# A change to a kernel

A Trainium2 kernel in raw Bass. Each change is traced through the code before it is run; then its result is given, and at the end why.

## The inputs

From the reference program:

~~~python
D_MODEL = 1024
BATCH = 1
SEQ = 256
DEPTH = 2
N_A_LAYERS = DEPTH // 2
N_B_LAYERS = DEPTH - N_A_LAYERS
HG_HEADS = 8
HG_DK = D_MODEL // HG_HEADS
HG_DV = D_MODEL // HG_HEADS
HG_KEY = HG_HEADS * HG_DK
HG_VAL = HG_HEADS * HG_DV
HG_CHUNK = 64
ATT_HEADS = 8
ATT_HD = D_MODEL // ATT_HEADS
ATT_SCALE = ATT_HD ** -0.5
MOBA_BLOCK = 256
MOBA_TOPK = 3
Q_CHUNK = 16
NUM_BUCKETS = 32
MAX_DISTANCE = 1024
N_GROUPS = 4
EXPERTS_PER_GROUP = 8
N_EXPERTS = N_GROUPS * EXPERTS_PER_GROUP
EXPERT_TOPK = 2
EXPERT_FF = D_MODEL // 2
ROW_BLOCK = 128
EPS = 1e-6
kernel_name = 'hgrn2_moba_yoco_hmoe'
_drawn_inputs = setup_inputs
def setup_inputs(seed: int = 0) -> dict:
    key = jax.random.key(seed)
    ks = jax.random.split(key, 24)
    def nrm(k, shape, scale):
        return jax.random.normal(k, shape, jnp.float32) * scale
    res = (2.0 * DEPTH) ** -0.5
    return {
        'x': nrm(ks[0], (BATCH, SEQ, D_MODEL), 1.0),
        'mix_norm': 1.0 + nrm(ks[1], (DEPTH, D_MODEL), 0.05),
        'ffn_norm': 1.0 + nrm(ks[2], (DEPTH, D_MODEL), 0.05),
        'hg_w_in': nrm(ks[3], (N_A_LAYERS, D_MODEL, 2 * HG_KEY + 2 * HG_VAL), D_MODEL ** -0.5),
        'hg_lb': nrm(ks[4], (N_A_LAYERS + 1, HG_KEY), 0.5),
        'hg_o_norm': 1.0 + nrm(ks[5], (N_A_LAYERS, HG_DV), 0.05),
        'hg_w_out': nrm(ks[6], (N_A_LAYERS, HG_VAL, D_MODEL), HG_VAL ** -0.5 * res),
        'kv_norm': 1.0 + nrm(ks[7], (D_MODEL,), 0.05),
        'w_kv': nrm(ks[8], (D_MODEL, 2 * ATT_HEADS * ATT_HD), D_MODEL ** -0.5),
        'k_norm': 1.0 + nrm(ks[9], (ATT_HD,), 0.05),
        'att_w_q': nrm(ks[10], (N_B_LAYERS, D_MODEL, ATT_HEADS * ATT_HD), D_MODEL ** -0.5),
        'q_norm': 1.0 + nrm(ks[11], (N_B_LAYERS, ATT_HD), 0.05),
        'att_w_o': nrm(ks[12], (N_B_LAYERS, ATT_HEADS * ATT_HD, D_MODEL), (ATT_HEADS * ATT_HD) ** -0.5 * res),
        'rel_bias': nrm(ks[13], (NUM_BUCKETS, ATT_HEADS), 0.5),
        'moe_w_group': nrm(ks[14], (DEPTH, D_MODEL, N_GROUPS), D_MODEL ** -0.5),
        'moe_b_group': nrm(ks[15], (DEPTH, N_GROUPS), 0.01),
        'moe_w_expert': nrm(ks[16], (DEPTH, D_MODEL, N_EXPERTS), D_MODEL ** -0.5),
        'moe_b_expert': nrm(ks[17], (DEPTH, N_EXPERTS), 0.01),
        'moe_w_in': nrm(ks[18], (DEPTH, N_EXPERTS, D_MODEL, 2 * EXPERT_FF), D_MODEL ** -0.5),
        'moe_w_out': nrm(ks[19], (DEPTH, N_EXPERTS, EXPERT_FF, D_MODEL), EXPERT_FF ** -0.5 * res),
    }
def setup_inputs(seed=0):
    import zlib
    import numpy as np
    out = dict(_drawn_inputs(seed))
    spreads = {}
    factors = {'kv_norm': 4.582,
     'k_norm': 8.0,
     'q_norm': 5.829,
     'moe_b_group': 6.703,
     'moe_b_expert': 5.332}
    for name, (base, spread) in spreads.items():
        noise = np.random.default_rng([zlib.crc32(name.encode()), seed]).standard_normal(out[name].shape)
        drawn = base * np.exp(spread * noise) if base else spread * noise
        out[name] = __import__('jax').numpy.asarray(drawn.astype(out[name].dtype))
    for name, factor in factors.items():
        out[name] = (out[name] * factor).astype(out[name].dtype)
    return out
~~~

## The kernel

This version passes the check below. Parts that the changes do not touch are left out, as marked.

~~~python
import concourse.bass as bass
from concourse import mybir
from contextlib import ExitStack
FP32 = mybir.dt.float32
I32 = mybir.dt.int32
U8 = mybir.dt.uint8
ALU = mybir.AluOpType
ACT = mybir.ActivationFunctionType
AX = mybir.AxisListType
P = 128
T = 256
TT = T // P
D = 1024
KD = D // P
H = 8
LEVELS = 7
NG, EG = 4, 8
E = NG * EG
FF = 512
KF = FF // P
# ... lines 21 to 23 left out
BLK = 32
CAP = 32
# ... lines 26 to 34 stand in the diff
MAXPASS = T // CAP
MIX0, MOE0 = 0, 10
MIX1 = MOE0 + QC * QUADS - EXTRAS
MOE1 = MIX1 + 8
MOE = [MOE0, MOE1]
# ... lines 40 to 45 stand in the diff
LATE = SMALL + 204 + 2 * KD * (NG + E) + P
(POW_MIX0, _, POW_O, _, _, _, POW_FFN0, _, POW_MIX1, _, POW_K, _, POW_Q, _, POW_FFN1, _) = range(1, 17)
def build(nc, x, hg_w_in, hg_w_out, w_kv, att_w_q, att_w_o, rel_bias, moe_w_in, moe_w_out, c_turned, c_rows, c_first, c_late, c_masks, c_bucket, c_future, out):
    with ExitStack() as ctx:
        def sb(name, shape, dt=FP32):
            return ctx.enter_context(nc.sbuf_tensor(name, shape, dt))
        def sem(name):
            return ctx.enter_context(nc.semaphore(name))
        ctx.enter_context(nc.allow_non_contiguous_dma(reason="small vectors spread over partitions"))
        ps = ctx.enter_context(nc.psum_tensor("ps", [P, 8, 512], FP32))
        bias_dram = nc.dram_tensor("bias_scratch", (H, P * (NR + 1)), FP32, kind="Internal").ap()
        ring = sb("ring", [P, RING, 4096])
        xs = sb("xs", [P, TT, D])
        first = sb("first", [P, FIRST])
        late = sb("late", [P, LATE])
# ... lines 61 to 67 stand in the diff
        wrow = first[:, P + 5 * KD:P + 7 * KD].rearrange("p (l k) -> p l k", k=KD)
        lbl = first[:, P + 7 * KD:FIRST].rearrange("p (a h) -> p a h", h=H)
# ... lines 70 to 85 left out
        def region(i, k=1):
            return work[:, i:i + k, :].rearrange("p r n -> p (r n)")
# ... lines 88 to 111 left out
        bias = region(7).rearrange("p (h s) -> p h s", s=T)
# ... lines 113 to 116 left out
        x_rows = xs[:].rearrange("p a (k q) -> p a k q", k=KD)
        x_out = region(6).rearrange("p (a n) -> p a n", n=D)
# ... lines 119 to 122 left out
        hid = region(1)[:, 1536:2048]
        hid_rows = hid.rearrange("p (k q) -> p q k", k=KF)
        hidT = region(5)[:, 1408:1920].rearrange("p (k s) -> p k s", s=P)
        pickr = region(5)[:, 0:256].rearrange("p (a e s) -> p a e s", a=TT, s=BLK)
        pick = region(5)[:, 640:896].rearrange("p (a e s) -> p a e s", a=TT, s=BLK)
        pickw = region(5)[:, 896:1152].rearrange("p (a e s) -> p a e s", a=TT, s=BLK)
        spread = region(5)[:, 1152:1408]
# ... lines 130 to 145 left out
        rbw = region(6)[0:32, 1024:1032]
# ... lines 147 to 168 stand in the diff
        nt_done = sem("normed_transposed")
# ... lines 170 to 172 left out
        lev_done, upd_ready, pred_done = sem("level_done"), sem("level_operands"), sem("level_scores")
# ... lines 174 to 177 left out
        rb_done, rb_ready = sem("bias_row_done"), sem("bias_row_ready")
# ... lines 179 to 185 stand in the diff
        rows_done = sem("first_rows_done")
        up_done, exp_done, silu_ready, hid_ready = (
            sem(n) for n in ("up_done", "silu_tanh", "silu_ready", "hidden_ready"))
# ... lines 189 to 194 stand in the diff
        sc_done, mx_ready, ex_done, pn_ready = (sem(n) for n in ("scores_done", "max_ready", "probs_exp",
                                                                 "probs_ready"))
        pt_done, pT_ready, pv_done = sem("probs_transposed"), sem("probT_ready"), sem("pv_done")
# ... lines 198 to 206 stand in the diff
        def in_extra(r, it):
# ... lines 208 to 210 left out
        def last_quad(it, u):
            return is_int(it, ITERS - 1) and u == UN - 1
# ... lines 213 to 222 left out
        def down_view(c):
            return c.rearrange("p (k n) -> p k n", n=D)
        def rows_view(c):
            return c.rearrange("p (k n) -> p k n", n=2 * FF)
        def rows_of(w, half):
            return w[half * 512:(half + 1) * 512, :].rearrange("(p k) n -> p k n", k=KD // 2)
        def down_rows(w):
            return w.rearrange("(p k) n -> p k n", k=KF)
        def tile_half(lhs, a, j):
            return lhs[:, 4 * j:4 * j + 4, a * P:(a + 1) * P]
        def quarter(c, j, half):
            return rows_view(chunk(c + j))[:, :, half * 512:(half + 1) * 512]
# ... lines 235 to 246 left out
        def is_int(v, n):
            return type(v) is int and v == n
        block = ctx.enter_context(nc.Block())
        @block.sync
        def _(sp):
# ... lines 252 to 261 left out
            def read(c):
                if c >= MIX1:
                    return ((kq_done, 7), (kq_done, 7), (kq_done, 14), (kq_done, 14), (av_done, 1), (av_done, 4),
                            (pr_done, 13), (pr_done, 14))[c - MIX1]
                if c >= MOE0:
                    return expert_read(0, c - MOE0 + EXTRAS)
                return ((f_done, 2), (f_done, 4), (q_done, 7), (q_done, 7), (vg_done, 3), (vg_done, 4), (vg_done, 6),
                        (vg_done, 8), (pr_done, 6), (pr_done, 7))[c]
            def load(c, dst, src):
                if c >= RING:
                    sp.wait_ge(*read(c - RING))
                sp.dma_start(dst, src).then_inc(loaded[c % RING], 16)
# ... lines 274 to 280 stand in the diff
# ... lines 281 to 300 left out
            for i, ks in enumerate((slice(0, 2), slice(2, 4), slice(4, KD))):
                sp.dma_start(up_view(MIX0)[:, ks, :], f_cols[:, ks, :])\
                  .then_inc(part_in[i] if i < 2 else loaded[MIX0 % RING], 16)
            load(MIX0 + 1, up_view(1), cols(hg_w_in[0], 3))
# ... lines 305 to 311 stand in the diff
            sp.wait_ge(nt_done, 4)
            sp.wait_ge(ms_ready, 2)
            sp.dma_start(xs[:], c_rows.rearrange("(a p) n -> p a n", p=P)).then_inc(x_natural, 16)
            for j in range(2):
                load(MIX0 + 8 + j, rows_view(chunk(MIX0 + 8 + j)), row_half(hg_w_out[0], j))
            def expert_chunk(layer, j, e, copy, c):
                if j < 2:
                    copy(rows_view(c), rows_of(moe_w_in[layer, e], j))
                else:
# ... lines 321 to 336 stand in the diff
                        if r == RING + EXTRAS:
                            load_freed(r)
                        return
                    expert_chunk(layer, r % QC // GRP, it * (GRP * UN) + (GRP * (r // QC) + r % GRP),
                                 lambda dst, src: load_expert(layer, r, dst, src, it), home(layer, r, it))
# ... lines 342 to 348 stand in the diff
# ... lines 349 to 352 left out
                def load_last_up(it):
                    r = QC * UN - 2 * GRP
                    for part in range(2):
                        ks = slice(part * (KD // 4), (part + 1) * (KD // 4))
                        for x in range(GRP):
                            c = ring_chunk(layer, r + x, it)
                            if not part:
                                sp.wait_ge(*expert_read(layer, r + x - RING, it))
                            sp.dma_start(rows_view(chunk(c))[:, ks, :], rows_of(moe_w_in[layer, E - GRP + x], 1)[:, ks, :])\
# ... lines 362 to 376 stand in the diff
                sp.wait_ge(nblk_ready, layer + 1)
                n = sp.value_load(nblk[0:1, layer:layer + 1], min_val=1, max_val=MAXPASS)
                with sp.If(n > 1):
                    sp.wait_ge(down_done, 2 * ((layer + 1) * QUADS - UN))
                    with sp.Fori(1, n) as b:
                        with sp.Fori(0, QUADS) as q:
                            v = b * QUADS + q - (QUADS - 1)
                            sp.wait_ge(s["x"], v)
# ... lines 385 to 414 stand in the diff
# ... lines 415 to 428 left out
            def roots(i, n):
                for a in range(TT):
# ... lines 431 to 447 stand in the diff
        @block.scalar
        def _(act):
# ... lines 450 to 464 left out
            for hp in range(4):
                part = f_all[:, hp * 512:(hp + 1) * 512]
                if hp < 2:
                    act.wait_ge(f_scaled, hp + 1)
# ... lines 469 to 474 stand in the diff
# ... lines 475 to 520 left out
            def over(layer):
# ... lines 522 to 524 left out
                with act.If(n > 1):
                    with act.Fori(1, n) as b:
                        with act.Fori(0, QUADS) as q:
                            v = b * QUADS + q - (QUADS - 1)
# ... lines 529 to 539 stand in the diff
                def router_columns(a):
                    act.wait_ge(nt_done, 2 * ((2, 6)[layer] + a) + 2 - a)
                    act.copy(hrT[:, 4:8, :], ps[:, 2 * a + 1, :].rearrange("p (k t) -> p k t", t=P)).then_inc(hT_act, 1)
                for a in range(TT):
                    if a:
                        router_columns(1)
                    act.wait_ge(x_added, 5 * layer + 2 * a + 3)
                    act.activation(ps[:, 2 + 2 * a:4 + 2 * a, :].rearrange("p b n -> p (b n)"), xs[:, a, :], ACT.Square, scale=D ** -0.5,
                                   accum_out=ms[:, a:a + 1]).then_inc(ms_ready, 1)
                    if a == 0:
                        router_columns(0)
                act.wait_ge(gap_ready, layer + 1)
                act.activation(ex, gap, ACT.Exp).then_inc(gap_exp, 1)
                P0 = layer * QUADS
                def gathered(it, u):
                    q = P0 + u
                    for half in range(2):
                        act.wait_ge(gat_done, it * (2 * UN) + (2 * q + half + 1))
                        if half == 0 and not (type(it) is int and it * UN + q < 2):
                            act.wait_ge(up_done, it * (2 * UN) + 2 * (q - 1))
                        weighted_columns(layer, u % 2, half, 4 + half).then_inc(xg_ready, 1)
                def body(it):
                    for u in range(UN):
                        q = P0 + u
                        first = is_int(it, 0) and u == 0
                        if not last_quad(it, u) and not first:
                            gathered(it, u + 1)
                        act.wait_ge(up_done, it * (2 * UN) + (2 * q + 1))
                        if not (type(it) is int and it * UN + q < 1):
                            act.wait_ge(hid_ready, it * UN + q)
# ... lines 570 to 575 stand in the diff
                                act.wait_ge(c_done, it * (4 * UN) + 4 * q)
                            act.copy(y[:, half * 512:(half + 1) * 512], ps[:, 6 + half, :]).then_inc(y_ready, 1)
                act.wait_ge(gat_done, 2 * P0 + 2)
                weighted_columns(layer, 0, 1, 1).then_inc(xg_ready, 2)
                over_quads(act, body, lambda: over(layer))
# ... lines 581 to 584 left out
            def rows_and_squares(m, between=lambda: None):
                dst = kq_rows[m]
                act.wait_ge(kq_done, 7 * m + 1)
                act.copy(dst[:, 1, 0:512], ps[:, 4 * m, :]).then_inc(copied, 1)
# ... lines 589 to 594 stand in the diff
# ... lines 595 to 645 left out
        def _(dve):
# ... lines 647 to 671 left out
            def in_rows(v):
                return v.rearrange("p (q k) -> p k q", k=4)
# ... lines 674 to 947 left out
            def over(layer):
# ... lines 949 to 951 left out
                with dve.If(n > 1):
                    dve.tensor_scalar(shifted, pos, 0.0, None, ALU.add).then_inc(s["shift"], 1)
                    dve.wait_ge(s["shift"], 1)
                    dve.memset(mark[:, 2:3], 0.0).then_inc(s["x"], 1)
                    with dve.Fori(1, n) as b:
                        dve.tensor_scalar(shifted, shifted, -float(CAP), None, ALU.add).then_inc(s["shift"], 1)
                        dve.wait_ge(s["shift"], b + 1)
                        dve.memset(mark[:, 4:5], 0.0)
                        with dve.Fori(0, QUADS) as q:
# ... lines 961 to 968 left out
                            dve.scalar_tensor_tensor(en, en, 1.0, ps[:, 6, :], ALU.add, ALU.mult).then_inc(s["silu"], 1)
                            dve.wait_ge(s["silu"], v)
# ... lines 971 to 977 stand in the diff
# ... lines 978 to 990 left out
            def moe(layer):
# ... lines 992 to 1031 left out
                def body(it):
                    for u in range(UN):
                        last = last_quad(it, u)
                        weigh(it, u)
                        if not last:
# ... lines 1037 to 1069 stand in the diff
                                              accum_out=ms[:, XR + b:XR + b + 1]))
# ... lines 1071 to 1131 left out
            for h in range(H + 1):
# ... lines 1133 to 1140 left out
                if h >= 1:
# ... lines 1142 to 1144 left out
                    dve.tensor_scalar(prob[:, h - 1, P:NR], prob[:, h - 1, P:NR], einv[:, h - 1, 1:2], None,
# ... lines 1146 to 1153 stand in the diff
                return pe.matmul(o, l, r, start=start, stop=stop)
            def tr(o, i):
                return pe.transpose(o, i, ident)
            def arrived(c, it=0):
                pe.wait_ge(loaded[c % RING], it * (16 * TURNS) + 16 * (c // RING + 1))
# ... lines 1159 to 1365 left out
            def hidden_T(bank, signal):
# ... lines 1367 to 1378 stand in the diff
                    i = tr(ps[:, bank, a * P:(a + 1) * P], pickw[:, a].rearrange("p e s -> p (e s)"))
                if signal is not None:
                    i.then_inc(signal, 1)
            def over(layer):
# ... lines 1383 to 1385 left out
                with pe.If(n > 1):
                    with pe.Fori(1, n) as b:
                        with pe.Fori(0, QUADS) as q:
                            v = b * QUADS + q - (QUADS - 1)
                            pe.wait_ge(s["pick"], v)
# ... lines 1391 to 1410 stand in the diff
                                for half in range(2):
                                    i = mm(ps[:, 2 * a + half, :], spread[:, a * P:(a + 1) * P],
# ... lines 1413 to 1419 stand in the diff
# ... lines 1420 to 1448 left out
                def combine(it, u, a, half, start, stop):
                    q = P0 + u
                    pe.wait_ge(s_ready, it * UN + (q + 1))
# ... lines 1452 to 1459 stand in the diff
                        q = P0 + u
                        n0 = type(it) is int and it * UN + q < 1
                        def group_in(r):
                            for x in range(GRP):
                                if in_extra(r + x, it):
# ... lines 1465 to 1471 stand in the diff
                        r = QC * u
                        group_in(r)
                        first = is_int(it, 0) and u == 0
                        if first:
                            pe.wait_ge(first_rows, layer + 1)
                            for k in range(KD // 2):
                                for gate_up in range(2):
# ... lines 1479 to 1485 stand in the diff
                            mm(ps[:, 0, 0:E], ones[:], asg[:, 0, :], True, False)
                            mm(ps[:, 0, 0:E], ones[:], asg[:, 1, :], False, True).then_inc(count_done, 1)
# ... lines 1488 to 1520 left out
                        if not last:
                            group_in(r)
                            for half in range(2):
# ... lines 1524 to 1551 stand in the diff
                    for h in range(H):
# ... lines 1553 to 1556 left out
# ... lines 1557 to 1565 stand in the diff
                product(bank + 3, S[:, 3], quarter(c, 1, 1)).then_inc(kq_done, 1)
# ... lines 1567 to 1574 left out
# ... lines 1575 to 1586 stand in the diff
# ... lines 1587 to 1646 left out
    masks = np.zeros((P, LEVELS + 1, P), np.uint8)
    masks[i, 0, i] = 1
# ... lines 1649 to 1667 left out
    first = np.concatenate(
        [np.eye(P), columns(v["mix_norm"][0])]
        + [rows(a) for a in (v["kv_norm"], v["mix_norm"][1], v["ffn_norm"][0], v["ffn_norm"][1], v["ffn_norm"][0],
                             v["ffn_norm"][1])] + [columns(v["hg_lb"][a]) for a in range(2)], axis=1)
# ... lines 1672 to 1678 left out
    first, late = (np.ascontiguousarray(a, dtype=np.float32) for a in (first, late))
# ... lines 1680 to 1688 left out
def kernel(**inputs):
# ... lines 1690 to 1696 stand in the diff
# ... lines 1697 to 1705 left out
~~~

## The check

Each version is built for the chip and then run in the instruction-level simulator with its race detector on. The run must end, and the outputs must be finite and agree with the reference within bounds. A version can fail by a data race, a semaphore race, a deadlock, NaN or inf, wrong values, a read of memory that it has not written, or a refusal by the build. The simulator fills memory that was never written with NaN and refuses most reads of bytes that still belong to an earlier tile.

## Change 1, to the kernel above

~~~diff
--- before.py
+++ after.py
@@ -26,9 +26,10 @@
 GRP = P // BLK
 QUADS = E // GRP
 QC = 3 * GRP
-EXTRAS = 3
+EXTRAS = 4
 RING = 8
-EXTRA_HOME = {RING: 0, RING + 1: 1, 0: 2}
+SPARE = 3
+EXTRA_HOME = {RING: 0, RING + 1: 1, 0: 2, RING + 2: SPARE}
 UN = 2
 ITERS = QUADS // UN
 TURNS = QC * UN // RING
@@ -40,6 +41,9 @@
 NR = 3 * P
 KQ_SUMS, KQ_COPIED = (14, 21), (3, 6)
 OUT_SUMS = (7, 28)
+LAST_DOWN = [(slice(0, 1), slice(0, D)), (slice(1, 2), slice(0, D)), (slice(2, KF), slice(0, 512)),
+             (slice(2, 3), slice(512, D)), (slice(3, KF), slice(512, 768)), (slice(3, KF), slice(768, D))]
+LAST_COLUMNS = [slice(0, 512), slice(512, 768), slice(768, D)]
 XR = 16
 FIRST = P + 7 * KD + 2 * H
 SMALL = P + BLK + E
@@ -61,7 +65,8 @@
         ident = first[:, 0:P]
         before = late[:, 0:P]
         ones = sb("ones", [P, P])
-        masks = sb("masks", [P, LEVELS + 1, P], U8)
+        spare = sb("spare", [P, 4096])
+        masks = spare[:, 0:(LEVELS + 1) * P // 4].bitcast(U8).rearrange("p (l t) -> p l t", t=P)
         slot = late[:, P:P + BLK]
         prio = late[:, P + BLK:P + BLK + E]
         wcol = first[:, P:P + 5 * KD].rearrange("p (w k) -> p w k", k=KD)
@@ -147,22 +152,23 @@
         bucket = region(6)[0:32, 1040:1040 + NR]
         future = region(6)[0:H, 1430:1430 + NR]
         brow = region(6)[0:H, 0:NR]
-        extra = [region(6, 2), region(3, 2), region(0, 2)]
+        extra = [region(6, 2), region(3, 2), region(0, 2), spare[:]]
         loaded = [sem(f"slot_loaded{i}") for i in range(RING)]
         x_in = [sem(f"x_tile_in{a}") for a in range(TT)]
         first_in, late_in, x_squared = sem("first_small_in"), sem("small_in"), sem("x_tile1_squared")
         x_natural, sources_ready = sem("x_rows_in"), sem("level_sources_packed")
         part_in = [sem(f"first_heads_rows{i}_in") for i in range(2)]
         rb_in = sem("rel_bias_in")
-        key_part_in = sem("first_key_rows_in")
+        key_part_in = [sem(f"key_rows{j}_first_columns_in") for j in range(2)]
         extra_in = [sem(f"extra_slot{i}_loaded") for i in range(EXTRAS)]
         biasload, biasout = sem("bias_in"), sem("bias_out")
         setup = sem("memsets_done")
         dv = sem("dve_step")
         ms_ready, rstd_ready, eps_added = sem("ms_ready"), sem("rstd_ready"), sem("ffn_eps_added")
         x_added, moe_added = sem("residual_added"), sem("experts_added")
+        most_added = sem("all_but_last_quad_added")
         up_part_in = sem("last_up_first_half_in")
-        down_part_in = [sem(f"last_down_part{k}_in") for k in range(KF)]
+        down_part_in = [sem(f"last_down_part{i}_in") for i in range(len(LAST_DOWN) - 1)]
         count_done = sem("counts_done")
         diag_ready, row_done, row_ready = sem("scales_on_diagonal"), sem("scale_row_done"), sem("scale_row_and_columns_ready")
         f_scaled = sem("first_heads_scaled")
@@ -179,7 +185,8 @@
         rt_done, gap_ready, gap_exp = sem("router_done"), sem("logit_gaps"), sem("logit_exps")
         picked = sem("places_picked")
         first_pick, first_rows = sem("first_quad_tile0_picked"), sem("first_quad_half_gathered")
-        first_k_done, first_part_in = sem("first_row_block_done"), sem("first_freed_parts_in")
+        first_k_done = sem("first_row_blocks_done")
+        freed_in = sem("freed_row_blocks_in")
         asg_ready, pos_done, nblk_ready = sem("assigned"), sem("positions_done"), sem("blocks_ready")
         pick_ready, pickw_ready, gat_done, xg_ready = (sem(n) for n in ("pick_ready", "pickw_ready", "gather_done",
                                                                         "gathered_ready"))
@@ -189,6 +196,7 @@
         ht_done, hidT_ready = sem("hidden_transposed"), sem("hiddenT_ready")
         st_done, s_ready = sem("spread_transposed"), sem("spread_ready")
         down_done, y_ready, c_done = sem("down_done"), sem("y_ready"), sem("combine_done")
+        quarter_down, quarter_y, quarter_c = (sem(f"last_third_quarter_{n}") for n in ("down_done", "y_ready", "combined"))
         kq_done, sq_done, kqn_ready, tkq_done, kqT_ready = (sem(n) for n in ("kq_done", "kq_squares", "kq_normed",
                                                                              "kq_transposed", "kqT_ready"))
         av_done, av_ready = sem("att_v_done"), sem("att_v_ready")
@@ -198,9 +206,8 @@
         copied, kq_final = sem("products_copied"), sem("kq_rows_final")
         sums_ready = sem("quarter_sums_ready")
         out_done = sem("out_done")
-        ov = [{n: sem(f"over{l}_{n}") for n in ("w", "wd", "shift", "picked", "pick", "gat", "xg", "st", "sp", "up", "exp",
-                                                "silu", "hid", "ht", "hidT", "y", "ye", "c", "x", "back",
-                                                "end")}
+        ov = [{n: sem(f"over{l}_{n}") for n in ("w", "shift", "picked", "pick", "gat", "xg", "turned", "sp", "products",
+                                                "exp", "silu", "hid", "hidT", "ye", "c", "x", "back", "end")}
               for l in range(2)]
         def chunk(c):
             return ring[:, c % RING, :]
@@ -274,7 +281,12 @@
             def load_expert(layer, r, dst, src, it):
                 c = ring_chunk(layer, r, it)
                 if in_extra(r, it):
-                    if layer == 0:
+                    if EXTRA_HOME[r] == SPARE:
+                        if layer == 0:
+                            sp.wait_ge(pred_done, LEVELS + 1)
+                        else:
+                            sp.wait_ge(down_done, 2)
+                    elif layer == 0:
                         sp.wait_ge(o_done, 4)
                         sp.wait_ge(og_ready, 2 * TT)
                         if r == 0:
@@ -305,7 +317,7 @@
             sp.dma_start(rbw, rel_bias).then_inc(rb_in, 16)
             sp.dma_start(bucket, c_bucket).then_inc(rb_in, 16)
             sp.dma_start(future, c_future).then_inc(rb_in, 16)
-            sp.dma_start(masks[:], c_masks).then_inc(late_in, 16)
+            sp.dma_start(masks, c_masks).then_inc(late_in, 16)
             sp.dma_start(late[:], c_late).then_inc(late_in, 16)
             for c, j in enumerate((0, 1, 6, 4, 7, 5)):
                 load(MIX0 + 2 + c, up_view(MIX0 + 2 + c), cols(hg_w_in[0], j))
@@ -321,16 +333,16 @@
                     copy(down_view(c), down_rows(moe_w_out[layer, e]))
             def experts(layer):
                 def load_freed(r0):
-                    for part, ks in ((0, slice(0, 1)), (1, slice(1, KD // 2))):
-                        if part:
+                    for part, ks in enumerate((slice(0, 1), slice(1, 2), slice(2, KD // 2))):
+                        if part == 2:
                             sp.wait_ge(*expert_read(layer, 0, 0))
                         else:
-                            sp.wait_ge(first_k_done, layer + 1)
+                            sp.wait_ge(first_k_done, 2 * layer + part + 1)
                         for r in range(r0, r0 + GRP - 1):
                             c = ring_chunk(layer, r, 0)
                             def copy(dst, src):
                                 sp.dma_start(dst[:, ks, :], src[:, ks, :])\
-                                  .then_inc(loaded[c % RING] if part else first_part_in, 16)
+                                  .then_inc(loaded[c % RING] if part == 2 else freed_in, 16)
                             expert_chunk(layer, r % QC // GRP, GRP * (r // QC) + r % GRP, copy, chunk(c))
                 def load_next(r, it):
                     if freed(r, it):
@@ -342,7 +354,11 @@
                 def body(it):
                     order = list(range(QC * UN))
                     if is_int(it, 0):
-                        order = order[1:7] + order[8:10] + order[0:1] + order[7:8] + order[10:]
+                        spared = RING + 2
+                        order = order[1:7] + [spared] + order[8:10] + order[0:1] + order[7:8] + order[11:]
+                        if layer:
+                            order.remove(spared)
+                            order.insert(0, spared)
                     if is_int(it, ITERS - 1):
                         order = order[:-2 * GRP]
                     for r in order:
@@ -362,15 +378,13 @@
                               .then_inc(loaded[c % RING] if part else up_part_in, 16)
                 def load_last_down(it):
                     r = QC * UN - GRP
-                    parts = [(k, slice(0, D)) for k in range(KF - 1)] + [(KF - 1, slice(0, 512)), (KF - 1, slice(512, D))]
-                    for i, (k, cs) in enumerate(parts):
+                    for i, (ks, cs) in enumerate(LAST_DOWN):
                         for x in range(GRP):
                             c = ring_chunk(layer, r + x, it)
                             if not i:
                                 sp.wait_ge(*expert_read(layer, r + x - RING, it))
-                            sp.dma_start(down_view(chunk(c))[:, k:k + 1, cs],
-                                         down_rows(moe_w_out[layer, E - GRP + x])[:, k:k + 1, cs])\
-                              .then_inc(loaded[c % RING] if i == KF else down_part_in[i], 16)
+                            sp.dma_start(down_view(chunk(c))[:, ks, cs], down_rows(moe_w_out[layer, E - GRP + x])[:, ks, cs])\
+                              .then_inc(down_part_in[i] if i < len(down_part_in) else loaded[c % RING], 16)
                 over_quads(sp, body, lambda: over(layer))
             def over(layer):
                 s = ov[layer]
@@ -385,30 +399,31 @@
                             for j in range(2 * GRP):
                                 expert_chunk(layer, j // GRP, q * GRP + j % GRP,
                                              lambda dst, src: sp.dma_start(dst, src).then_inc(s["w"], 16), chunk(j))
-                            sp.wait_ge(s["up"], v)
+                            sp.wait_ge(s["products"], v * 2 - 1)
                             for j in range(GRP):
                                 expert_chunk(layer, 2, q * GRP + j,
-                                             lambda dst, src: sp.dma_start(dst, src).then_inc(s["wd"], 16), chunk(j))
+                                             lambda dst, src: sp.dma_start(dst, src).then_inc(s["w"], 16), chunk(j))
                     sp.wait_ge(s["end"], 1)
             experts(0)
             c = MIX1
-            for i, w in enumerate((w_kv[:, 0:D], att_w_q[0], w_kv[:, D:2 * D], att_w_o[0])):
-                half_of = rows_of if i < 3 else row_half
+            for half in range(2):
                 for j in range(2):
-                    if c == MIX1:
-                        sp.wait_ge(*read(c - RING))
-                        for ks in (slice(0, 2), slice(2, 4)):
-                            sp.dma_start(rows_view(chunk(c))[:, ks, :], half_of(w, j)[:, ks, :])\
-                              .then_inc(loaded[c % RING] if ks.start else key_part_in, 16)
-                    else:
-                        load(c, rows_view(chunk(c)), half_of(w, j))
+                    if half == 0:
+                        sp.wait_ge(*read(c + j - RING))
+                    sp.dma_start(quarter(c, j, half), rows_of(w_kv[:, 0:D], j)[:, :, half * 512:(half + 1) * 512])\
+                      .then_inc(loaded[(c + j) % RING] if half else key_part_in[j], 16)
+            c += 2
+            for i, w in enumerate((att_w_q[0], w_kv[:, D:2 * D], att_w_o[0])):
+                half_of = rows_of if i < 2 else row_half
+                for j in range(2):
+                    load(c, rows_view(chunk(c)), half_of(w, j))
                     c += 1
             experts(1)
-            for i in range(4):
-                a, half = i % 2, slice((i // 2) * 512, (i // 2 + 1) * 512)
-                sp.wait_ge(moe_added, 4 + i + 1)
-                sp.dma_start(out[0, a * P:(a + 1) * P, half], x_out[:, a, half]).then_inc(out_done, 16)
-            sp.wait_ge(out_done, 16 * 4)
+            for n, cs in enumerate(LAST_COLUMNS):
+                for a in range(TT):
+                    sp.wait_ge(moe_added, TT * (len(LAST_COLUMNS) + n) + a + 1)
+                    sp.dma_start(out[0, a * P:(a + 1) * P, cs], x_out[:, a, cs]).then_inc(out_done, 16)
+            sp.wait_ge(out_done, 16 * TT * len(LAST_COLUMNS))
             sp.wait_ge(biasout, 16)
         @block.gpsimd
         def _(pool):
@@ -431,17 +446,11 @@
                     root(i + a, a * n, (a + 1) * n)
             pool.memset(region(4), 0.0).then_inc(setup, 1)
             roots(POW_MIX0, 1)
-            pool.wait_ge(rb_ready, 1)
-            pool.dma_start(bias_dram.rearrange("h (p n) -> h p n", p=P)[:, :, 0:NR],
-                           brow.unsqueeze(1).to_broadcast([H, P, NR])).then_inc(biasout, 16)
             for g in range(4):
                 root(POW_O + g, 4 * g, 4 * g + 4)
             ffn_roots(POW_FFN0)
             for a in range(TT):
                 root(POW_MIX1 + a, XR + a, XR + a + 1)
-            pool.wait_ge(biasout, 16)
-            pool.wait_ge(kq_done, 2)
-            pool.dma_start(bias, bass.AP(bias_dram.tensor, P - 1, [[NR, P], [P * (NR + 1), H], [1, T]])).then_inc(biasload, 16)
             roots(POW_K, H)
             roots(POW_Q, H)
             ffn_roots(POW_FFN1)
@@ -469,6 +478,10 @@
                 else:
                     act.wait_ge(f_done, hp + 1)
                 act.activation(part, part if hp < 2 else ps[:, heads_bank(0, hp), :], ACT.Tanh, scale=0.5).then_inc(f_exp, 1)
+                if hp == 2:
+                    act.wait_ge(rb_ready, 1)
+                    act.dma_start(bias_dram.rearrange("h (p n) -> h p n", p=P)[:, :, 0:NR],
+                                  brow.unsqueeze(1).to_broadcast([H, P, NR])).then_inc(biasout, 16)
             def hold_product(a, half, bank):
                 act.activation(q_part(a, half), ps[:, bank, :].rearrange("p (h t) -> p h t", t=P), ACT.Copy,
                                scale=QSCALE).then_inc(copied, 1)
@@ -529,11 +542,11 @@
                             act.wait_ge(s["gat"], v)
                             weighted_columns(layer, 1, 0, 4)
                             weighted_columns(layer, 1, 1, 5).then_inc(s["xg"], 1)
-                            act.wait_ge(s["st"], v)
+                            act.wait_ge(s["turned"], v * 2 - 1)
                             act.copy(spread, ps[:, 4, 0:T]).then_inc(s["sp"], 1)
-                            act.wait_ge(s["up"], v)
+                            act.wait_ge(s["products"], v * 2 - 1)
                             act.activation(en, ps[:, 6, :], ACT.Tanh, scale=0.5).then_inc(s["exp"], 1)
-                            act.wait_ge(s["y"], v)
+                            act.wait_ge(s["products"], v * 2)
                             act.copy(y, ps[:, 6:8, :].rearrange("p b n -> p (b n)")).then_inc(s["ye"], 1)
                     act.wait_ge(s["end"], 1)
             def moe(layer):
@@ -570,6 +583,15 @@
                         act.activation(en, ps[:, 6, :], ACT.Tanh, scale=0.5).then_inc(exp_done, 1)
                         if first:
                             gathered(it, u + 1)
+                        if last_quad(it, u):
+                            act.wait_ge(down_done, it * (2 * UN) + (2 * q + 1))
+                            act.wait_ge(c_done, it * (4 * UN) + 4 * q)
+                            act.copy(y[:, 0:512], ps[:, 6, :]).then_inc(y_ready, 1)
+                            act.wait_ge(quarter_down, layer + 1)
+                            act.copy(y[:, LAST_COLUMNS[1]], ps[:, 7, 0:256]).then_inc(quarter_y, 1)
+                            act.wait_ge(down_done, it * (2 * UN) + (2 * q + 2))
+                            act.copy(y[:, LAST_COLUMNS[2]], ps[:, 5, 0:256]).then_inc(y_ready, 1)
+                            continue
                         for half in range(2):
                             act.wait_ge(down_done, it * (2 * UN) + (2 * q + 1 + half))
                             if not (type(it) is int and it * UN + q < 1):
@@ -589,6 +611,10 @@
                 act.wait_ge(kq_done, 7 * m + 3)
                 for a in range(TT):
                     act.copy(dst[:, a, 512:D], ps[:, 4 * m + 2, :]).then_inc(copied, 1)
+                if m == 0:
+                    act.wait_ge(biasout, 16)
+                    act.wait_ge(down_done, 2)
+                    act.dma_start(bias, bass.AP(bias_dram.tensor, P - 1, [[NR, P], [P * (NR + 1), H], [1, T]])).then_inc(biasload, 16)
                 for n, (a, half) in enumerate(((0, 0), (0, 1), (1, 1), (1, 0))):
                     act.wait_ge(kq_final, 4 * m + n + 1)
                     if m == 0:
@@ -971,7 +997,7 @@
                             dve.scalar_tensor_tensor(hid_rows, en.rearrange("p (q k) -> p q k", k=KF), 0.5,
                                                      ps[:, 7, :].rearrange("p (q k) -> p q k", k=KF), ALU.mult, ALU.mult)\
                                .then_inc(s["hid"], 1)
-                            dve.wait_ge(s["ht"], v)
+                            dve.wait_ge(s["turned"], v * 2)
                             dve.tensor_copy(hidT, ps[:, 5, :].rearrange("p (k s) -> p k s", s=P))\
                                .then_inc(s["hidT"], 1)
                             dve.wait_ge(s["c"], v)
@@ -1037,33 +1063,55 @@
                             pick_for(it, u + 1)
                         silu(it, u)
                         spread_out(it, u)
+                        if last:
+                            q = P0 + u
+                            dve.wait_ge(c_done, it * (4 * UN) + 4 * q)
+                            dve.wait_ge(gat_done, it * (2 * UN) + (2 * q + 2))
+                            add_most(layer)
                 over_quads(dve, body, lambda: over(layer))
-            def add_experts(layer, half):
+            def add_most(layer):
                 for a in range(TT):
-                    dve.wait_ge(c_done, 4 * (layer + 1) * QUADS - 3 + 2 * half + a)
-                    dst = x_rows[:, a, 4 * half:4 * half + 4, :]
+                    so_far = ps[:, 2 * a:2 * a + 2, :].rearrange("p b (q k) -> p b q k", k=4)
+                    rows = xs[:, a, :].rearrange("p (b k q) -> p b k q", b=2, k=4)
                     if layer == 0:
-                        dve.tensor_tensor(dst, dst, in_rows(ps[:, 2 * a + half, :]), ALU.add).then_inc(moe_added, 1)
+                        i = dve.tensor_tensor(rows, rows, so_far.rearrange("p b q k -> p b k q"), ALU.add)
                     else:
-                        dve.tensor_tensor(x_out[:, a, half * 512:(half + 1) * 512].rearrange("p (q k) -> p q k", k=4),
-                                          dst.rearrange("p k q -> p q k"),
-                                          ps[:, 2 * a + half, :].rearrange("p (q k) -> p q k", k=4), ALU.add)\
-                           .then_inc(moe_added, 1)
+                        i = dve.tensor_tensor(x_out[:, a, :].rearrange("p (b q k) -> p b q k", b=2, k=4),
+                                              rows.rearrange("p b k q -> p b q k"), so_far, ALU.add)
+                    i.then_inc(most_added, 1)
+            def add_last(layer, n):
+                cs = LAST_COLUMNS[n]
+                half = cs.start // 512
+                lo, hi = cs.start - 512 * half, cs.stop - 512 * half
+                for a in range(TT):
+                    if n == 1:
+                        dve.wait_ge(quarter_c, 2 * layer + a + 1)
+                    else:
+                        dve.wait_ge(c_done, 4 * (layer + 1) * QUADS - 3 + 2 * half + a)
+                    dve.wait_ge(most_added, 2 * layer + a + 1)
+                    last = ps[:, 2 * a + half, lo:hi]
+                    if layer == 0:
+                        dst = x_rows[:, a, 4 * half:4 * half + 4, lo // 4:hi // 4]
+                        i = dve.tensor_tensor(dst, dst, in_rows(last), ALU.add)
+                    else:
+                        i = dve.tensor_tensor(x_out[:, a, cs], x_out[:, a, cs], last, ALU.add)
+                    i.then_inc(moe_added, 1)
             def first_columns(dst, w):
                 for a in range(TT):
                     dve.wait_ge(nt_done, 8 + a + 1)
                     dve.tensor_tensor(dst[:, 0:4, a * P:(a + 1) * P], ps[:, 4 + 2 * a, :].rearrange("p (k t) -> p k t", t=P),
                                       wcol[:, w, 0:4].unsqueeze(2).to_broadcast([P, 4, P]), ALU.mult).then_inc(hT_dve, 1)
             moe(0)
-            add_experts(0, 0)
+            add_last(0, 0)
             first_columns(hkvT, 1)
-            add_experts(0, 1)
-            dve.wait_ge(key_part_in, 16)
+            add_last(0, 1)
+            add_last(0, 2)
+            dve.wait_ge(key_part_in[0], 16)
             column_difference(MIX1, KQ_SUMS[0])
             dve.wait_ge(hT_dve, 6)
             dve.wait_ge(hT_act, 6)
             tile_sums(hkvT, four_sums(4), KQ_SUMS[0])
-            dve.wait_ge(moe_added, 4)
+            dve.wait_ge(moe_added, TT * len(LAST_COLUMNS))
             for b in range(TT):
                 link(dve.tensor_tensor_reduce(out=xn[:, b, :], in0=xs[:, b, :], in1=xs[:, b, :], scale=1.0,
                                               scalar=0.0, op0=ALU.mult, op1=ALU.add,
@@ -1146,8 +1194,8 @@
                                       ALU.mult).then_inc(pn_ready, 1)
             projected_and_routed(1, MIX1 + 6, oT)
             moe(1)
-            for half in range(2):
-                add_experts(1, half)
+            for n in range(len(LAST_COLUMNS)):
+                add_last(1, n)
         @block.tensor
         def _(pe):
             def mm(o, l, r, start=True, stop=True):
@@ -1367,12 +1415,13 @@
                 for k in range(KF):
                     i = tr(ps[:, bank, k * P:(k + 1) * P], hid[:, k * P:(k + 1) * P])
                 i.then_inc(signal, 1)
-            def down(weights, half, ks):
+            def down(weights, half, ks, bank=None, lo=None):
+                bank, width = (6 + half, 512) if bank is None else (bank, 256)
+                cs = slice(half * 512 + (lo or 0), half * 512 + (lo or 0) + width)
                 for k in ks:
                     for x in range(GRP):
                         rows = slice(x * BLK, (x + 1) * BLK)
-                        i = mm(ps[rows, 6 + half, :], hidT[:, k, rows],
-                               down_view(weights[x])[:, k, half * 512:(half + 1) * 512], k == 0, k == KF - 1)
+                        i = mm(ps[rows, bank, 0:width], hidT[:, k, rows], down_view(weights[x])[:, k, cs], k == 0, k == KF - 1)
                 return i
             def spread_T(bank, signal):
                 for a in range(TT):
@@ -1391,20 +1440,20 @@
                             gather(q, 4, 0, None)
                             gather(q, 5, 1, s["gat"])
                             pe.wait_ge(s["xg"], v)
-                            spread_T(4, s["st"])
-                            pe.wait_ge(s["w"], v * (16 * 2 * GRP))
+                            spread_T(4, s["turned"])
+                            pe.wait_ge(s["w"], v * (16 * 3 * GRP) - 16 * GRP)
                             for half in range(2):
                                 w = [chunk(GRP * half + x) for x in range(GRP)]
                                 for gate_up in range(2):
                                     i = up(w, half, 1, gate_up, range(KD // 2))
-                            i.then_inc(s["up"], 1)
+                            i.then_inc(s["products"], 1)
                             pe.wait_ge(s["hid"], v)
-                            hidden_T(5, s["ht"])
+                            hidden_T(5, s["turned"])
                             pe.wait_ge(s["hidT"], v)
-                            pe.wait_ge(s["wd"], v * (16 * GRP))
+                            pe.wait_ge(s["w"], v * (16 * 3 * GRP))
                             for half in range(2):
                                 i = down([chunk(x) for x in range(GRP)], half, range(KF))
-                            i.then_inc(s["y"], 1)
+                            i.then_inc(s["products"], 1)
                             pe.wait_ge(s["ye"], v)
                             pe.wait_ge(s["sp"], v)
                             for a in range(TT):
@@ -1413,7 +1462,7 @@
                                            y[:, half * 512:(half + 1) * 512], False, False)
                             i.then_inc(s["c"], 1)
                     pe.wait_ge(s["end"], 1)
-            def moe(layer, meanwhile=lambda a: None):
+            def moe(layer, meanwhile=lambda: None):
                 P0 = layer * QUADS
                 def gather_for(it, u):
                     q = P0 + u
@@ -1452,8 +1501,13 @@
                     if start:
                         pe.wait_ge(nblk_ready, layer + 1)
                     pe.wait_ge(y_ready, it * (2 * UN) + (2 * q + 1 + half))
-                    mm(ps[:, 2 * a + half, :], spread[:, a * P:(a + 1) * P],
-                       y[:, half * 512:(half + 1) * 512], start, stop).then_inc(c_done, 1)
+                    combined(a, slice(half * 512, (half + 1) * 512), start, stop).then_inc(c_done, 1)
+                def combined(a, cs, start, stop):
+                    return mm(ps[:, 2 * a:2 * a + 2, :].rearrange("p b n -> p (b n)")[:, cs],
+                              spread[:, a * P:(a + 1) * P], y[:, cs], start, stop)
+                def last_quarters(weights, ks):
+                    down(weights, 1, ks, 7, 0)
+                    down(weights, 1, ks, 5, 256)
                 def body(it):
                     for u in range(UN):
                         last = last_quad(it, u)
@@ -1465,7 +1519,7 @@
                                     pe.wait_ge(extra_in[EXTRA_HOME[r + x]], 16 * (layer + 1))
                                 else:
                                     if freed(r + x, it):
-                                        pe.wait_ge(first_part_in, 16 * (GRP - 1) * (layer + 1))
+                                        pe.wait_ge(freed_in, 2 * 16 * (GRP - 1) * (layer + 1))
                                     arrived(ring_chunk(layer, r + x, it), it)
                         def group(r):
                             return [home(layer, r + x, it) for x in range(GRP)]
@@ -1479,7 +1533,7 @@
                                     if k == 0 and not n0:
                                         pe.wait_ge(y_ready, 2 * q - 1 + gate_up)
                                     i = up(group(r), 0, 0, gate_up, [k])
-                                if k == 0:
+                                if k < 2:
                                     i.then_inc(first_k_done, 1)
                             i.then_inc(rows_done, 1)
                             second_half(range(2, 4)).then_inc(gat_done, 1)
@@ -1524,28 +1578,39 @@
                                 down(group(r), half, range(KF)).then_inc(down_done, 1)
                             for half in range(2):
                                 for a in range(TT):
-                                    combine(it, u, a, half, first, False)
+                                    combine(it, u, a, half, first, is_int(it, ITERS - 1))
                             continue
-                        for k in range(KF - 1):
-                            pe.wait_ge(down_part_in[k], 16 * GRP * (layer + 1))
-                            for half in range(2):
-                                down(group(r), half, [k])
-                        pe.wait_ge(down_part_in[KF - 1], 16 * GRP * (layer + 1))
-                        down(group(r), 0, [KF - 1]).then_inc(down_done, 1)
-                        combine(it, u, 0, 0, False, True)
+                        def part_in(i):
+                            pe.wait_ge(down_part_in[i], 16 * GRP * (layer + 1))
+                        for k in range(2):
+                            part_in(k)
+                            down(group(r), 0, [k])
+                            last_quarters(group(r), [k])
+                        part_in(2)
+                        down(group(r), 0, range(2, KF)).then_inc(down_done, 1)
+                        pe.wait_ge(most_added, 2 * layer + 2)
+                        for a in range(TT):
+                            combine(it, u, a, 0, True, True)
+                        part_in(3)
+                        last_quarters(group(r), [2])
+                        meanwhile()
+                        part_in(4)
+                        down(group(r), 1, [KF - 1], 7, 0).then_inc(quarter_down, 1)
+                        pe.wait_ge(quarter_y, layer + 1)
+                        for a in range(TT):
+                            combined(a, LAST_COLUMNS[1], True, True).then_inc(quarter_c, 1)
                         group_in(r)
-                        down(group(r), 1, [KF - 1]).then_inc(down_done, 1)
-                        combine(it, u, 1, 0, False, True)
+                        down(group(r), 1, [KF - 1], 5, 256).then_inc(down_done, 1)
+                        pe.wait_ge(y_ready, it * (2 * UN) + (2 * q + 2))
                         for a in range(TT):
-                            meanwhile(a)
-                            combine(it, u, a, 1, False, True)
+                            combined(a, LAST_COLUMNS[2], True, True).then_inc(c_done, 1)
                 over_quads(pe, body, lambda: over(layer))
             def columns_T(half, a):
-                pe.wait_ge(moe_added, 2 * half + a + 1)
+                pe.wait_ge(moe_added, TT * (len(LAST_COLUMNS) - 1) * half + a + 1)
                 for k in range(4 * half, 4 * half + 4):
                     i = tr(ps[:, 4 + 2 * a + half, (k % 4) * P:(k % 4 + 1) * P], xs[:, a, k * P:(k + 1) * P])
                 i.then_inc(nt_done, 1)
-            moe(0, lambda a: columns_T(0, a))
+            moe(0, lambda: [columns_T(0, a) for a in range(TT)])
             def heads_transposes(src, bank0, n0):
                 for a in range(TT):
                     pe.wait_ge(kqn_ready, n0 + a + 1)
@@ -1557,9 +1622,14 @@
             def keys_or_queries(m, lhs, S, first, between=lambda: None):
                 c, bank, s = MIX1 + 2 * m, 4 * m, KQ_SUMS[m]
                 first(bank, tile_half(lhs, 0, 0), quarter(c, 0, 0)).then_inc(kq_done, 1)
-                arrived(c + 1)
+                if m:
+                    arrived(c + 1)
+                else:
+                    pe.wait_ge(key_part_in[1], 16)
                 pe.wait_ge(hT_act, 5 + 3 * m)
                 product(bank + 1, tile_half(lhs, 0, 1), quarter(c, 1, 0)).then_inc(kq_done, 1)
+                if m == 0:
+                    arrived(c + 1)
                 pe.wait_ge(sums_ready, s + 2)
                 product(bank + 2, S[:, 0], quarter(c, 0, 1)).then_inc(kq_done, 1)
                 pe.wait_ge(sums_ready, s + 4)
@@ -1575,12 +1645,11 @@
                 pe.wait_ge(copied, KQ_COPIED[m] + 3)
                 product(bank + 2, tile_half(lhs, 1, 1), quarter(c, 1, 0)).then_inc(kq_done, 1)
             def first_keys(bank, left, right):
-                pe.wait_ge(key_part_in, 16)
+                pe.wait_ge(key_part_in[0], 16)
                 pe.wait_ge(hT_dve, 5)
                 product(bank, left, right, range(2))
                 for a in range(TT):
                     columns_T(1, a)
-                arrived(MIX1)
                 return product(bank, left, right, range(2, 4))
             def first_queries(bank, left, right):
                 arrived(MIX1 + 2)
@@ -1690,7 +1759,7 @@
     import numpy as _np
     import concourse.bacc as _bacc
     from concourse.bass_utils import run_bass_kernel_spmd as _run
-    nc = _bacc.Bacc("TRN2", target_bir_lowering=False, num_devices=1)
+    nc = _bacc.Bacc("TRN2", target_bir_lowering=False, num_devices=1, dynamic_dma_scratch_size=1024)
     arrays, args = {}, []
     def give(name, a):
         arrays[name] = a
~~~

### Trace

1. Hunks in order.
   - Constants: EXTRAS 4, `SPARE`, fourth extra home for r=10; `LAST_DOWN`, `LAST_COLUMNS`.
   - Buffers: `spare` [P,4096] fp32; `masks` becomes a U8 view of it.
   - Semaphores: `key_part_in` pair, `most_added`, five `down_part_in`, `freed_in`, three `quarter_*`; `ov` names merged to `turned`, `products`, `w`.
   - SP: spare load waits, `load_freed` in three parts, new order, last down in six parts, keys by column half, six output DMAs.
   - Pool loses both bias DMAs; ACT gains them.
   - ACT and DVE: last quad split into columns; `add_most`, `add_last`.
   - PE: `down` with a bank and `lo`; last quad in banks 6, 7, 5; combines restart in banks 0 to 3.
   - Launch: DMA scratch 1024.

2. Space. `spare` adds 16384 bytes per partition and `masks` gives back 1024, so growth is 15360. The scratch argument falls to 1024. Against the usual 16 KiB carveout that frees 15360, which balances. The total cannot be formed. No Pool DMA remains in the printed lines. The mask view is 8*128/4 = 256 fp32 columns, or 1024 bytes, as [8,128] U8: the shape fits.

3. Does the spare load overwrite masks still in use? Layer 0 waits `pred_done, LEVELS + 1` = 8. The increments of `pred_done` are left out. Its variable name suggests the predicated copy, but that stays unproved. In layer 1 the wait is `down_done, 2`. Chunk r=10 is read only by quad 0's down product in layer 0, whose two increments give 2. That closes layer 1.

4. Ring numbering. MIX1 = 10+96-4 = 102, MOE1 = 110. In trip 0 the ring holds r=1..7 and 11 as its first eight chunks, provided the hidden `ring_chunk` subtracts the extras below r. r=12,13,14 then replace r=1,2,3. `load_freed` starts at RING+EXTRAS = 12. Parts 0 and 1 wait `first_k_done` 1 and 2 (3 and 4 in layer 1). PE increments for k=0 and k=1. `freed_in` gets 2 parts * 3 DMAs * 16 = 96 and PE waits 96, then 192. Part 2 gives `loaded` its single 16. Counts agree.

5. Merged overflow semaphores. For v=1 the first `w` wait is 192-64 = 128, eight DMAs. The four down DMAs are issued only after `products` reaches 1, which PE signals after that wait, so they cannot meet it early. The second wait is 192. `turned` goes 1 (spread), 2 (hidden), waited as 2v-1 and 2v; `products` goes 1 and 2. For v=8 these are 15 and 16. Each second increment follows the first consumer through `exp` and `hid`.

6. Key columns. `key_part_in[j]` gets 16 from one DMA each, and `loaded` gets one 16 per chunk. `first_keys` reads quarter (0,0) after `key_part_in[0]`; the second product waits `key_part_in[1]`. The S products come after `arrived(c + 1)`. What covers chunk c's right half before `product(bank + 2, S[:, 0], quarter(c, 0, 1))`? `sums_ready` needs differences of those columns by DVE, whose waits are left out; `column_difference(MIX1, ...)` itself is hidden. Left open.

7. Bias DMAs. The read back into region(7) waits `biasout, 16` and `down_done, 2`. ACT has already passed `kq_done, 3`, at least as strong as the removed Pool wait for 2. The outward DMA waits `rb_ready, 1` between the tanh of head groups 2 and 3; whether PE can reach the bias row by then is in left-out lines. Both DMAs are on ACT, a legal issuer.

8. Last down product. Part 0 carries k=0, part 1 k=1, part 2 k=2,3 of columns 0:512, part 3 k=2 of 512:1024, part 4 k=3 of 512:768, part 5 k=3 of 768:1024. PE's reads match: after part 3 it runs `last_quarters` for k=2, after part 4 bank 7 with k=3, after `group_in` bank 5 with k=3. Each bank holds one open group per quadrant, so the start at k=0 clears nobody else's bits. Could ACT's `ps[:, 7, 0:256]` read meet PE's bank 5 writes? Different banks, so no. Bank 5's earlier reader in the last quad is in left-out lines.

9. Partial sums. The second last quad now stops its groups. `add_most` waits `c_done` 24+4 = 28 and `gat_done` 12+4 = 16 in layer 0, so all seven quads are in and the last gather has finished. Layer 1 gives 60 and 32. It reads banks 2a and 2a+1 in the order b, k, q: three free dims, and one PSUM input beside an SBUF one. The old mapping, column 4q+k to 128k+q, is kept. PE restarts banks 0..3 only after `most_added` 2*layer+2.

10. Last combine, layer 0. `y_ready` 15 lets half 0 go to banks 0 and 2, with `c_done` 29 and 30. `quarter_y` 1 then lets columns 512:768 go to bank 1 (a=0) and bank 3 (a=1), columns 0:256 of each, with `quarter_c` 1 and 2. After `group_in`, the bank 5 product and `y_ready` 16, columns 768:1024 go to the same banks 1 and 3, columns 256:512, with `c_done` 31 and 32. The start flag clears bits over the whole bank but not data, so the finished quarter's values stay.

11. Is DVE's read of that quarter ordered before the second write? DVE runs `dve.wait_ge(quarter_c, 2 * layer + a + 1)` and reads `ps[:, 2 * a + half, lo:hi]`, which is bank 1 columns 0:256 for a=0. It signals `moe_added`. PE, before `combined(a, LAST_COLUMNS[2], True, True)`, waits only for the down chunks and `y_ready`. That comes from ACT, which waited `down_done` 16, raised by PE. No DVE progress enters this chain: `most_added` was waited on earlier and covers only the earlier sum. PE first waits on `moe_added` again in `columns_T(1, a)`, after both combines. So the DVE read and the PE write share bank 1, all quadrants, in either order or at once. The same holds for bank 3, and in layer 1.

12. Does disjointness of columns save it? The Trainium skill's PSUM page states that two engines in one bank and quadrant collide even at disjoint columns, and that guarding must be by bank. In layer 0 DVE also runs `first_columns` in between, which can delay its read. The replaced code read each bank only after that bank's final combine, so this exposure is new.

13. Outputs. `moe_added` totals 6 per layer. The output DMA waits 6+2n+a+1, up to 12, matching the order of `add_last`. The second `columns_T` waits 2*2+a+1 = 5, 6. The end wait is 16*6 = 96. All agree.

14. Weighing. Counts, layouts and weight arrivals hold where printed. Hidden places (mask release, bias row order) show no fault. The firm finding is the unordered sharing of banks 1 and 3 by DVE and PE in the last quad. Bytes do not overlap, so a detector that looks only at bytes would let it through, and usual timing may keep the two apart. A bank-level ordering check would stop there. The forecast is a PSUM bank conflict, with considerable doubt.

Verdict before the run: it fails with a data race (chance of passing: 47 in 100).

### Result

The version failed with a data race.

~~~text
PsumBankConflict: PSUM bank conflict (core 0): PE WRITE(ps) and the earlier DVE READ(ps) both use PSUM bank 1, partitions 0-31, and nothing orders them: the earlier instruction is DVE instruction #262 and engine PE is only synchronized with DVE instructions through #259.
Prior Instruction I-2307 : DVE TensorTensor wait:S[all_but_last_quad_added]>=1 out=[dt.float32@xs_set+512:[[2048, 128], [128, 4], [1, 64]]] in=[dt.float32@xs_set+512:[[2048, 128], [128, 4], [1, 64]], dt.float32@ps_set+512:[[4096, 128], [1, 4], [4, 64]]] op=AluOpType.add  update:S[experts_added]++1
Current Instruction I-4692 :  PE Matmult wait:S[y_ready]>=16 out=[dt.float32@ps_set+768:[[4096, 128], [1, 256]]] in=[dt.float32@work_set+2816:[[16384, 128], [1, 256]], dt.float32@work_set+11392:[[16384, 128], [1, 128]]] start_tensor_calc=True stop_tensor_calc=True tile_size=(128, 128) tile_position=(0, 0)  update:S[combine_done]++1
~~~

## Trying a fix

Step 11 found this. DVE #262 is the layer 0 `add_last(0, 1)` read of bank 1 for a=0, raising `moe_added` to 3; the PE write at `ps_set+768` is `combined(a, LAST_COLUMNS[2], True, True)`. PE's knowledge of DVE ends at #259. Bank 3 and layer 1 share the slip.

~~~diff
--- before.py
+++ after.py
@@ -1604,4 +1604,5 @@
                         pe.wait_ge(y_ready, it * (2 * UN) + (2 * q + 2))
                         for a in range(TT):
+                            pe.wait_ge(moe_added, TT * (len(LAST_COLUMNS) * layer + 1) + a + 1)
                             combined(a, LAST_COLUMNS[2], True, True).then_inc(c_done, 1)
                 over_quads(pe, body, lambda: over(layer))
~~~

The waits are 3 and 4 in layer 0, 9 and 10 in layer 1: exactly the reads of banks 1 and 3. DVE reaches them after `quarter_c`, and `first_columns` needs only transposes that `meanwhile()` already issued, so no cycle forms. The count of `moe_added` is unchanged. A later fault may have been hidden, above all in the key weights' right half or the mask release. Passing is likelier than not. Chance of passing: 77 in 100.

The patched version passed the check.

The run confirms that the two waits order the pair in banks 1 and 3, in both layers; the patched version was not run on a chip. The patch cures the fault. Each wait goes no further than its own tile's read, so tile 0's combine is not held for tile 1's read. It gives up the overlap of DVE's quarter read with PE's last combine of that tile; the column split stays. One wait for 4 and 10 before the loop would also do, but holds tile 0 longer.

## Why change 1 failed

The deciding rule is in the message and on the Trainium skill's PSUM page: two engines need ordering per bank and quadrant, disjoint columns included. The old kernel finished each bank with one combine before DVE read it, and that protected these lines. By the PSUM page, an overlap on a chip raises `PSUM_COLLISION` and can corrupt the read; whether timing makes them overlap was not run.

The trace in hindsight. Step 11 decided it and named the pair, banks and columns; step 12 supplied the bank rule, which the page gives per bank and quadrant; guarding by whole bank is its simple form, not a must. Step 9's order b, k, q holds for layer 0 only: in layer 1 `add_most` reads `so_far` as b, q, k and permutes `rows` instead, which harms nothing. Recounted: `c_done` 28 and 60, `gat_done` 16 and 32, `y_ready` 15 and 16, `freed_in` 96 and 192, `w` 128 and 192, and the output wait of 96 hold. Step 11 left out one detail: in layer 0 `meanwhile()` makes PE wait for `moe_added` 1 and 2, before the quarter combine, too early to cover the quarter's read.

Step 14's doubt about a byte-only detector is settled: the check orders by bank. Steps 3, 4, 6, 7 and 8 rested partly on left-out lines; the patched version keeps those places and passed, which clears them in the simulator only. The trace named no second fault, and none showed.

To carry over. When a change splits a PSUM result into column pieces that are finished and read at different times, list each piece's bank and quadrants, and check that every TensorE write there is ordered, directly or through other waits, against each read or write by another engine in the same bank and quadrant, even where the columns are disjoint.
